# A change to a kernel

A Trainium2 kernel in raw Bass. Each change is traced through the code before it is run; then its result is given, and at the end why.

## The inputs

From the reference program:

~~~python
D_MODEL = 1024
BATCH = 1
SEQ = 256
DEPTH = 2
CTX_LEN = 256
GRID_W = 64
N_HEADS = 8
HEAD_DIM = 64
V_DIM = 2 * HEAD_DIM
QK_W = N_HEADS * 2 * HEAD_DIM
ATTN_WIDTH = N_HEADS * V_DIM
N_FGROUPS = 4
FGROUP_DIM = 128
FOURIER_WIDTH = N_FGROUPS * FGROUP_DIM
F_OFF = 2 * QK_W + ATTN_WIDTH
G_OFF = F_OFF + FOURIER_WIDTH
IN_WIDTH = G_OFF + 2 * D_MODEL
D_FF = 2816
AXIS_DIM = HEAD_DIM // 2
ROPE_BASE = 10000.0
Q_BLOCK = 128
N_MOD = 9
EPS = 1e-6
DEPTH_2 = 1
HEAD_DIM_A = 64
WIDTH_A = D_MODEL // 2
N_HEADS_A = WIDTH_A // HEAD_DIM_A
HEAD_DIM_B = 64
WIDTH_B = D_MODEL // 2
N_HEADS_B = WIDTH_B // HEAD_DIM_B
CONV_K = 5
CHUNK = 64
N_DIR = 2
N_GROUPS = 4
EXPERTS_PER_GROUP = 8
N_EXPERTS = N_GROUPS * EXPERTS_PER_GROUP
TOP_K = 2
D_EXPERT = D_MODEL // 4
N_MOD_2 = 6
NEG_INF = -1e30
SPLIT_WIDTHS = (3 * WIDTH_A, WIDTH_A, 2 * N_DIR * N_HEADS_A,
                2 * WIDTH_B, WIDTH_B, WIDTH_B, 2 * N_DIR * N_HEADS_B, 2 * D_MODEL)
D_IN = sum(SPLIT_WIDTHS)
def setup_inputs(seed=0):
    out = dict(first_inputs(seed))
    for name, value in second_inputs(seed + 1).items():
        if name != "x":
            out[name + "_2"] = value
    return out
def setup_inputs(seed=0):
    import zlib
    import numpy as np
    out = dict(_drawn_inputs(seed))
    spreads = {}
    factors = {'b_mod': 3.855,
     'b_gate': 8.0,
     'lam_params': 3.078,
     'subln_g': 2.938,
     'ada_b_2': 4.746,
     'norm_mix_g_2': 8.0,
     'norm_ffn_g_2': 8.0,
     'gdn_norm_g_2': 8.0,
     'mlstm_i_bias_2': 64.0,
     'mlstm_f_bias_2': 3.054,
     'mlstm_norm_g_2': 64.0,
     'final_norm_g_2': 8.107}
    for name, (base, spread) in spreads.items():
        noise = np.random.default_rng([zlib.crc32(name.encode()), seed]).standard_normal(out[name].shape)
        drawn = base * np.exp(spread * noise) if base else spread * noise
        out[name] = __import__('jax').numpy.asarray(drawn.astype(out[name].dtype))
    for name, factor in factors.items():
        out[name] = (out[name] * factor).astype(out[name].dtype)
    return out
~~~

## The kernel

This version passes the check below. Parts that the changes do not touch are left out, as marked.

~~~python
import itertools
import math
from contextlib import ExitStack
import numpy as np
import concourse.bass as bass
from concourse import mybir
ALU = mybir.AluOpType
ACT = mybir.ActivationFunctionType
AX = mybir.AxisListType
F32 = mybir.dt.float32
F32R = mybir.dt.float32r
D = 1024
# ... lines 13 to 87 left out
HELD = {"ffn": (6, 7), "mix": (5, 6, 7)}
AHEAD = {"ffn": 3, "in": 2, "gate": 2}
LAT = [(0, 256)]
BOTH = [(0, 256), (256, 512)]
class Ring:
    def __init__(self, tiles, book, known, name, held=None):
        self.tiles, self.book, self.known, self.name = tiles, book, known, name
        self.held, self.i = [held] * len(tiles), 0
    def take(self, *event):
        b = self.i
        self.i = (b + 1) % len(self.tiles)
        old, self.held[b] = self.held[b], event
        self.book[(self.name,) + event] = b
        return self.tiles[b], old
    def of(self, *event):
        return self.tiles[self.known[(self.name,) + event] if self.known else 0]
class Tally:
    def __init__(self, sem, book):
        self.sem, self.book, self.n = sem, book, 0
    def inc(self, *event, by=1):
        self.n += by
        if event:
            self.mark(*event)
        return self.sem, by
    def mark(self, *event):
        assert event not in self.book, event
        self.book[event] = (self.sem.name, self.n)
    def now(self):
        return self.sem, self.n
# ... lines 117 to 119 left out
        for load in loads:
            conds = [2] if load[0] == "ada" else [0, 1]
            self.steps += [(load, c, q, c == conds[0] and q == 0, c == conds[-1] and q == 3) for c in conds for q in range(4)]
    def take(self, n):
        new, self.steps = self.steps[:n], self.steps[n:]
        return new
# ... lines 126 to 153 left out
        for load in loads:
# ... lines 155 to 171 left out
MAIN = 32
# ... lines 173 to 264 left out
def program(nc, ws, cols_d, c0_d, c1_d, c2_d, c3_d, eup_d, edn_d, out_d, known):
    with ExitStack() as ctx:
        book = {}
        def sb(name, shape):
            return ctx.enter_context(nc.sbuf_tensor(name, shape, F32))
# ... lines 270 to 274 left out
        def at(*event):
            name, value = known[event] if known else ("columns_in", 1)
            return sems[name], value
# ... lines 278 to 283 left out
        out_stored = tally("out_stored")
        slot_full = [tally(f"slot{i}_full") for i in range(SLOTS)]
        unit_full = [tally(f"unit{i}_full") for i in range(UNITS)]
        sums = tally("psum_sum_done")
        moved = tally("pe_reordered")
# ... lines 289 to 294 left out
        masks = tally("pool_masks")
        mirrored = tally("pool_mirrored")
        X = sb("X", [128, 8, 512])
        wr = [sb(f"wr{i}", [128, SLOTW]) for i in range(SLOTS)]
        arena = (nc.sbuf_base + 31) // 32 * 32
        U = sb("U", [128, 8, 512])
        BIG = sb("BIG", [128, 24576])
        CA = sb("CA", [128, 2048])
        extra_ids = ctx.enter_context(nc.sbuf_tensor("extra_ids", [128, 48], mybir.dt.uint32))
        CC = sb("CC", [128, NC0])
        K = sb("K", [128, NCOL])
        M = sb("M", [128, 2, 2, 72])
        M2 = sb("M2", [128, 48])
        SC = sb("SC", [128, 3, 8])
        AB = sb("AB", [128, 2, 8])
        GT = sb("GT", [128, 2, 8])
        rs_at = (nc.sbuf_base + 31) // 32 * 32
        RS = sb("RS", [128, 512])
        st = sb("st", [128, 64])
        eps = sb("eps", [128, 1])
        acc_at = (nc.sbuf_base + 31) // 32 * 32
        ACC = sb("acc", [128, 1024])
        acc = [ACC[:, 0:512], ACC[:, 512:1024]]
        ROT = sb("rot", [128, 2048])
        rot_tiles = [ROT[:, 512 * i:512 * i + 512] for i in range(4)]
        ps_tiles = [ctx.enter_context(nc.psum_tensor(f"ps{i}", [128, 512], F32)) for i in range(7)]
        NB = ctx.enter_context(nc.psum_tensor("nb", [128, 512], F32))
# ... lines 322 to 324 left out
        psum = Ring(ps_tiles, book, known, "psum")
        rot = Ring(rot_tiles, book, known, "rot")
        off = [0]
# ... lines 328 to 337 left out
        def col(k, i=0, n=None):
            o, w = COLS[k]
            return K[:, o + i:o + (w if n is None else i + n)]
        ident, ones, bones = CC[:, 0:128], CC[:, 128:256], CC[:, 256:384]
# ... lines 342 to 351 left out
        def weights(load):
            return wr[slot_of[load]][:, 0:width(load)]
# ... lines 354 to 408 left out
                e.tensor_tensor(lv, raw_tile(sp.units[n]), hv.bitcast(F32), ALU.subtract).then_inc(*low_done.inc("low", event))
# ... lines 410 to 415 left out
        def transp(e, out, in_):
            k = in_.shape[0]
            return e.transpose(out, in_, CC[0:k, 0:k])
# ... lines 419 to 548 left out
        def dve_first_norm(e, name, segs, gain, scale, sp):
            def scaled(k):
                u, old = u_tiles.take("u", name, k)
                if old:
                    e.wait_ge(*at(*old))
                if k == 0:
                    e.wait_ge(*at("spread", name))
                e.tensor_tensor(u[:, :], X[:, k, :], NB[:, :], ALU.mult).then_inc(*dve.inc("scaled", name, k))
            def low(k):
# ... lines 558 to 584 left out
            dve_gains(e, segs, gain, scale, slice(4, 8))
            dve.mark("gains", 1)
            for k in range(4, 8):
# ... lines 588 to 594 stand in the diff
                    e.wait_ge(*at("stats", stats_before[prev]))
            else:
                q, old = rot.take("square sum", prev, k) if k < 7 else rot.take("stats", prev)
                if old:
# ... lines 599 to 606 stand in the diff
            e.wait_ge(*at("square", prev, k))
            if k == 1:
                e.wait_ge(*at("square", prev, 0))
            else:
                e.wait_ge(*at("square sum", prev, k - 1))
# ... lines 612 to 625 left out
        def pe_means(e, prev, T, nb_free):
            e.wait_ge(*at("scaled", nb_free, 7))
            e.wait_ge(*at("square sum", prev, 6))
            e.matmul(NB[:, 0:T], ones, RS[:, 0:T], start=True, stop=False, skip_group_check=True)
            e.wait_ge(*at("square", prev, 7))
            e.matmul(NB[:, 0:T], ones, rot.of("stats", prev)[:, 0:T], start=False, stop=True, skip_group_check=True).then_inc(
                *sums.inc("stats", prev))
            sums.mark("stats", prev, 0)
        def act_inverse_root(e, name, prev, T):
            e.wait_ge(*at("stats", prev))
            e.activation(NB[:, 0:T], NB[:, 0:T], ACT.Ln, scale=1.0 / D, bias=eps[:, :]).then_inc(*act.inc())
            e.wait_ge(*act.now())
            e.activation(NB[:, 0:T], NB[:, 0:T], ACT.Exp, scale=-0.5).then_inc(*act.inc("spread", name))
        def dve_gains(e, segs, gain, scale, ks=slice(0, 8)):
            nseg = len(segs)
            e.wait_ge(*dve.now())
            e.scalar_tensor_tensor(out=AB[:, 0:nseg, ks], in0=scale[:, :, ks], scalar=1.0,
                                   in1=gain[:, ks].unsqueeze(1).to_broadcast([128, nseg, ks.stop - ks.start]), op0=ALU.add,
                                   op1=ALU.mult).then_inc(*dve.inc())
        def act_square_half(e, prev, k, c):
            event = ("square sum", prev, k) if k < 7 else ("stats", prev)
# ... lines 647 to 711 left out
        def act_turn(e, name, prev, shift, sp):
            held = HELD[prev[0]]
# ... lines 714 to 737 left out
        def dve_turn(e, name, prev, segs, gain, scale, shift, sp, add):
            held = HELD[prev[0]]
# ... lines 740 to 800 left out
        def pe_first_halves(e, name, first, means, between):
# ... lines 802 to 825 left out
            between()
# ... lines 827 to 847 stand in the diff
                    dve.mark("u", name, k)
        def pe_pair_means(e, name, prev):
            e.wait_ge(*at("scaled", prev[:3], 7))
            e.wait_ge(*at("square sum", prev, 6))
# ... lines 852 to 877 left out
        def dve_norm_pair(e, name, first_gain, gain, scale):
# ... lines 879 to 882 left out
            for k in range(8):
                e.tensor_tensor(U[:, k, 0:256], X[:, k, 0:256], RS[:, 256:512], ALU.mult).then_inc(*dve.inc("scaled", name, k))
        def dve_first_block_out(e, first_gain, i):
            if i == 0:
                e.wait_ge(*at("first spread", "nmix"))
# ... lines 888 to 893 stand in the diff
                i = e.scalar_tensor_tensor(out=X[:, j, lo:hi], in0=b[:, lo:hi], scalar=gate[:, c, j:j + 1],
                                           in1=X[:, j, lo:hi], op0=ALU.mult, op1=ALU.add)
                i.then_inc(*dve.inc())
            dve.mark("x", name, j)
# ... lines 898 to 912 left out
        def pe_ffn(e, l, f, prev, segs, nb_free):
# ... lines 914 to 921 left out
            first = []
# ... lines 923 to 960 left out
            for half in range(2):
# ... lines 962 to 972 left out
                held = HELD["ffn"] if half and halves else ()
# ... lines 974 to 1005 left out
        def act_ffn(e, l, f, prev, segs, last_gain=None):
# ... lines 1007 to 1045 left out
        def dve_ffn(e, l, f, prev, segs, add=None):
# ... lines 1047 to 1118 left out
        ss = CA[:, 1408:1920].rearrange("p (a b) -> p a b", b=256)
# ... lines 1120 to 1196 left out
            def turn(n):
                h, s = jobs[n]
                nkt = 4 if s == 0 else 2
                for qb in range(2):
                    b, old = psum.take("aT", l, n, qb)
                    if old:
                        e.wait_ge(*at(*old))
                    e.wait_ge(*at("a", l, n, qb))
                    for k in range(nkt):
                        i = transp(e, b[:, k * 128:k * 128 + 128], PA[(n % 3) * 2 + qb][:, k * 128:k * 128 + 128])
                    i.then_inc(*moved.inc("a turned", l, n, qb))
# ... lines 1208 to 1579 left out
                e.tensor_tensor(ga[:, 0:T], ga[:, 0:T], SIDE[:, j, 0:T], ALU.add).then_inc(*dve.inc("both", l, j))
                e.wait_ge(*at("merged high", l, j))
                e.tensor_tensor(MGL[j][:, 0:T], ga[:, 0:T], MGH[:, j, 0:T].bitcast(F32), ALU.subtract).then_inc(*dve.inc("merged", l, j))
# ... lines 1583 to 1594 left out
        off[0] = 0
# ... lines 1596 to 1604 left out
        INV = big(4096, 32, 128)
# ... lines 1606 to 1617 left out
        terms = [BIG[:, uv_at + 2048 + 256 * i:uv_at + 2304 + 256 * i] for i in range(2)]
        expo_tiles = [BIG[:, uv_at + 2560 + 512 * i:uv_at + 3072 + 512 * i] for i in range(3)]
        solution = oaT.rearrange("p f t -> p (f t)")
        turned = [blocks, system]
# ... lines 1622 to 1626 left out
        CTE = CA[:, 1608:1992].rearrange("p (t x) -> p t x", t=2)
        CTB = CA[:, 1352:1608].rearrange("p (t a x) -> p t a x", t=2, a=2)
# ... lines 1629 to 1643 left out
        ym = BIG[:, uv_at + 2048:uv_at + 4096].rearrange("p (k t) -> p k t", t=256)
        gb = X[:, :, 256:512]
        vau = vtok.rearrange("p t (h e) -> p t h e", e=128)
        m2 = M2[:, :].rearrange("p (a c k) -> p a c k", c=1, k=8)
# ... lines 1648 to 1771 left out
        def row_all(e, out, parts, dr, h, first=False, last=True):
# ... lines 1773 to 1784 left out
        def act_row_high(e, tag, parts, src, p=slice(0, 64)):
            e.copy(parts[p, :], src[p, :]).then_inc(*act.inc("row high", tag))
        def dve_row_low(e, tag, parts, src, p=slice(0, 64)):
# ... lines 1788 to 1814 left out
                    e.tensor_tensor(dst[:, 2 * f + dr, :], psum.of("scaled", tag, f)[:, dr * 256:dr * 256 + 256], src[:, f, :],
                                    ALU.mult).then_inc(*dve.inc())
# ... lines 1817 to 2092 left out
            filler = itertools.chain(*[pe_conv_steps(e, "mlstm", n) for n in range(4, 8)])
# ... lines 2094 to 2674 left out
        def act_mlstm(e):
# ... lines 2676 to 2678 left out
            for h in range(8):
# ... lines 2680 to 2684 left out
                for dr in range(2):
                    for tt in range(2):
                        o = dr * 256 + tt * 128
                        e.activation(r[:, o:o + 128], b[:, o:o + 128], ACT.Exp,
                                     bias=CTB[:, tt, 0, 32 * dr + h:32 * dr + h + 1]).then_inc(*act.inc())
# ... lines 2690 to 2722 left out
        def dve_mlstm(e):
# ... lines 2724 to 2779 left out
            for f in range(4):
                centre(f)
                if f < 3:
# ... lines 2783 to 2825 stand in the diff
        PT = [over(f"PT{i}", 4096 + 22016 + 256 * i, [128, 256]) for i in range(2)]
# ... lines 2827 to 2831 left out
        off[0] = 0
# ... lines 2833 to 2841 left out
        logit = small(2, 36)
# ... lines 2843 to 2846 left out
        picks, cmb, posn, pm, beyond, place = (small(2, 32) for _ in range(6))
        count, extra, upto, before = (small(32) for _ in range(4))
        ca, cb = small(2, 1), small(2, 1)
# ... lines 2850 to 2856 stand in the diff
        t64 = RS[:, 128:192].rearrange("p (a e) -> p a e", e=32)
        acc_bank = [ps_tiles[i] for i in range(4)]
        up_psum = Ring([ps_tiles[4], ps_tiles[5]], book, known, "up psum")
        work_psum = Ring([ps_tiles[6], NB], book, known, "work psum")
        act_rot = Ring(rot_tiles, book, known, "act rot")
        eloads = expert_loads()
        last = [(len(loads) + i) % SLOTS for i in range(SLOTS)]
# ... lines 2864 to 2897 stand in the diff
                load = eloads[i]
                kind, n, h = load
                if n >= MAIN:
                    continue
# ... lines 2902 to 2909 stand in the diff
            for load in eloads:
                kind, n, h = load
                if n < MAIN:
                    continue
                e.wait_ge(*at(*free_with[load]))
                src = eup_d.rearrange("r (h w) -> (r h) w", h=2) if kind == "eup" else edn_d
# ... lines 2916 to 2920 left out
        def step(e, i):
            i.then_inc(*dve.inc())
            e.wait_ge(*dve.now())
# ... lines 2924 to 2943 left out
        def dve_pick_weights(e):
# ... lines 2945 to 2950 left out
            step(e, e.tensor_tensor(w2, w1, ex, ALU.mult))
            e.tensor_tensor(wsum, o1, w1.to_broadcast([128, 2, 8]), ALU.mult).then_inc(*dve.inc())
            step(e, e.tensor_tensor(t8, o2, w2.to_broadcast([128, 2, 8]), ALU.mult))
# ... lines 2954 to 2965 stand in the diff
            e.tensor_tensor(t4, g, m1.to_broadcast([128, 2, 4]), ALU.subtract).then_inc(*dve.inc("group exponents"))
            step(e, e.tensor_tensor(t32, groups(logit[:, :, 4:36]), of_group(gs), ALU.mult))
            step(e, e.tensor_reduce(ing, t32.rearrange("p t g i -> p t i g"), AX.X, ALU.add))
            dve_first_max(e, o1, ing, v1, g8, 8, t8, m2_)
            step(e, e.scalar_tensor_tensor(out=rest, in0=o1, scalar=-3.0e38, in1=ing, op0=ALU.mult, op1=ALU.add))
            dve_first_max(e, o2, rest, v2, g8, 8, t8, m2_)
            e.tensor_tensor(ex, v2, v1, ALU.subtract).then_inc(*dve.inc("runner up"))
# ... lines 2973 to 2993 stand in the diff
            step(e, e.tensor_reduce(extra.unsqueeze(2), more, AX.X, ALU.add))
            step(e, e.tensor_tensor_scan(upto, extra, extra, 0.0, ALU.add, ALU.bypass))
# ... lines 2996 to 3018 left out
            for tt in range(2):
                step(e, e.tensor_scalar(RS[:, :], iota, ca[:, tt, :], None, ALU.is_equal))
                for n in range(4):
                    c = 128 * QUADS.index(("beyond", n))
                    e.scalar_tensor_tensor(out=PM[:, tt, c:c + 128], in0=iota[:, 128 * n:128 * n + 128], scalar=cb[:, tt, :],
                                           in1=RS[:, 128 * n:128 * n + 128], op0=ALU.is_equal, op1=ALU.add).then_inc(*dve.inc())
                e.wait_ge(*dve.now())
# ... lines 3026 to 3077 stand in the diff
            b, old = work_psum.take("collected", g, n)
            if old:
# ... lines 3080 to 3088 stand in the diff
                    for part in (UTL, UTH):
                        i = e.matmul(b[:, o:o + 256], part[:, 2 * tt + k // 4, (k % 4) * 128:(k % 4) * 128 + 128],
# ... lines 3091 to 3102 stand in the diff
                e.wait_ge(*at(*old))
            if g == 0:
                e.wait_ge(*at("combine"))
            for a in range(2):
                rows = slot_rows(2 * g + a)
                for tt in range(2):
                    i = e.matmul(b[:, 32 * a:32 * a + 32], rows[tt], cmb[:, tt, :], start=tt == 0, stop=tt == 1, skip_group_check=True)
            i.then_inc(*sums.inc("slot weight sums", g))
# ... lines 3111 to 3115 left out
                e.tensor_tensor(t64[:, a, :], b[:, a, :], own[:, n, :] if kind == "first" else theirs[:, n, :], ALU.mult).then_inc(
                    *dve.inc())
# ... lines 3118 to 3162 left out
        def pe_return(e, p):
# ... lines 3164 to 3175 left out
                sums.mark("returned", p)
# ... lines 3177 to 3189 stand in the diff
                pe_up(e, b, 1)
# ... lines 3191 to 3218 left out
        def act_out(e, n):
            for h in range(2):
                e.wait_ge(*at("down", n, h))
                if n:
                    e.wait_ge(*at("returned", n - 1))
# ... lines 3224 to 3246 stand in the diff
            for j in range(8):
                e.wait_ge(*at("square", "moe", j))
                i = e.matmul(NB[:, 0:256], ones, squares[j], start=j == 0, stop=j == 7, skip_group_check=True)
            i.then_inc(*sums.inc("stats", "moe"))
# ... lines 3251 to 3255 left out
        def dve_out(e, n):
            for h in range(2):
                b = work_psum.of("out low", n, h)
                e.wait_ge(*at("out high", n, h))
                e.tensor_tensor(OL[:, 512 * h:512 * h + 512], b[:, :], OH[:, 512 * h:512 * h + 512].bitcast(F32),
                                ALU.subtract).then_inc(*dve.inc("out low", n, h))
        def dve_experts(e):
            for g in range(FOURS // 2):
                a, b = 2 * g, 2 * g + 1
# ... lines 3265 to 3280 stand in the diff
            e.dma_start(K[:, :], cols_d).then_inc(*columns_in.inc("columns", by=16))
            e.dma_start(CC[:, :], c0_d).then_inc(*ident_in.inc("ident", by=16))
            o = 128 * 4096
            for n, load in enumerate(loads):
# ... lines 3285 to 3293 left out
                if n >= SLOTS:
                    e.wait_ge(*at("slot free", loads[n - SLOTS]))
                e.dma_start(weights(load), ws[o:o + 128 * width(load)].rearrange("(p w) -> p w", p=128)).then_inc(
                    *slot_full[n % SLOTS].inc("loaded", load, by=16))
                o += 128 * width(load)
            sp_expert_loads(e)
# ... lines 3300 to 3306 stand in the diff
            pe_begin(e)
# ... lines 3308 to 3310 left out
            pe_ffn(e, 1, 0, ("ffn", 0, 1, 1), BOTH, ("ffn", 0, 1))
# ... lines 3312 to 3318 stand in the diff
        @block.scalar
        def _(e):
# ... lines 3321 to 3324 left out
            act_ffn(e, 1, 0, ("ffn", 0, 1, 1), BOTH)
# ... lines 3326 to 3332 stand in the diff
        @block.vector
        def _(e):
# ... lines 3335 to 3338 left out
            add = dve_ffn(e, 1, 0, ("ffn", 0, 1, 1), BOTH, add)
# ... lines 3340 to 3346 stand in the diff
        @block.gpsimd
        def _(e):
# ... lines 3349 to 3354 stand in the diff
    return np.ascontiguousarray(v.reshape(-1, 128).T)
# ... lines 3356 to 3408 left out
def columns(I):
# ... lines 3410 to 3413 left out
    def rows(v):
        r = np.zeros((64, 1), np.float32)
        r[0:8, 0], r[32:40, 0] = v[0], v[1]
        return r
# ... lines 3418 to 3437 left out
    low = [zero, zero, rows(I["mlstm_f_bias_2"][0]), -one]
# ... lines 3439 to 3441 left out
def kernel(**inputs):
    import concourse.bacc as _bacc
    from concourse.bass_utils import run_bass_kernel_spmd as _run
    I = {k: np.asarray(v) for k, v in inputs.items()}
# ... lines 3446 to 3450 left out
    known = None
    for _ in range(2):
        nc = _bacc.Bacc("TRN2", target_bir_lowering=False, num_devices=1, dynamic_dma_scratch_size=4096)
        ws = nc.dram_tensor("ws", (WORDS,), F32, kind="ExternalInput").ap()
        aps = {k: nc.dram_tensor(k, v.shape, F32, kind="ExternalInput").ap() for k, v in small.items()}
        out = nc.dram_tensor("out", (128, 2048), F32, kind="ExternalOutput").ap()
        known, loads = program(nc, ws, aps["cols"], aps["c0"], aps["c1"], aps["c2"], aps["c3"], aps["eup"],
# ... lines 3458 to 3468 left out
~~~

## The check

Each version is built for the chip and then run in the instruction-level simulator with its race detector on. The run must end, and the outputs must be finite and agree with the reference within bounds. A version can fail by a data race, a semaphore race, a deadlock, NaN or inf, wrong values, a read of memory that it has not written, or a refusal by the build. The simulator fills memory that was never written with NaN and refuses most reads of bytes that still belong to an earlier tile. The race detector takes semaphore waits and drains, with what follows from them, as order. Queue order serves between TensorE's matmuls and transposes, except in the row-tile case below; on another engine it does not order a compute instruction's write after an earlier compute instruction's read, whatever the distance. It also counts as data races, when nothing orders them, two engines on one PSUM bank and 32-partition quadrant, reads included; two matmuls from different row tiles of one tiling mode into one bank and quadrant; and two Pool instructions in which different Q7 cores both read or both write the same 16 partitions, the cores being counted from each operand's start partition. A wait on an engine's compute instruction covers its earlier compute instructions. Most reads of SBUF or PSUM bytes last written under another tensor's name are refused, padding included.

## Change 1, to the kernel above

~~~diff
--- before.py
+++ after.py
@@ -588,7 +588,8 @@
                 low(k)
         root, rinv = st[:, 48:52], st[:, 52:56]
         u_tiles = Ring([BIG[:, 8192 + 512 * i:8704 + 512 * i] for i in range(4)], book, known, "u tiles")
-        def act_square(e, prev, k, T, gain=None):
+        def act_square(e, prev, k, T, gain=None, x=None):
+            x = X[:, k, :] if x is None else x
             if k == 0:
                 q = RS
                 if prev in stats_before:
@@ -599,8 +600,8 @@
                     e.wait_ge(*at(*old))
             e.wait_ge(*at("x", prev, k))
             if gain is not None:
-                e.activation(q[:, T:2 * T], X[:, k, 0:T], ACT.Square, scale=gain[:, k:k + 1]).then_inc(*act.inc())
-            e.activation(q[:, 0:T], X[:, k, 0:T], ACT.Square).then_inc(*act.inc("square", prev, k))
+                e.activation(q[:, T:2 * T], x[:, 0:T], ACT.Square, scale=gain[:, k:k + 1]).then_inc(*act.inc())
+            e.activation(q[:, 0:T], x[:, 0:T], ACT.Square).then_inc(*act.inc("square", prev, k))
         def act_root_table(e):
             e.activation(st[:, 56:57], eps[:, :], ACT.Sqrt).then_inc(*act.inc())
         def dve_square_sum(e, prev, k, T):
@@ -827,21 +828,10 @@
             for g in range(4):
                 for k in range(8):
                     part(g, 1, k)
-        def act_norm_u(e, name, prev, shift):
-            act_inverse_root(e, name, prev, 256)
-            for k in range(8):
-                e.wait_ge(*at("scaled", name, k))
-                e.activation(U[:, k, 0:256], U[:, k, 0:256], ACT.Identity, bias=shift[:, 0, k:k + 1],
-                             scale=AB[:, 0, k:k + 1]).then_inc(*act.inc("u", name, k))
-        def dve_norm_u(e, name, gain, scale):
-            dve_gains(e, LAT, gain, scale)
-            e.wait_ge(*at("spread", name))
-            for k in range(8):
-                e.tensor_tensor(U[:, k, 0:256], X[:, k, 0:256], NB[:, 0:256], ALU.mult).then_inc(*dve.inc("scaled", name, k))
         def dve_last_norm(e, name, gain):
             e.wait_ge(*at("spread", name))
             for k in range(8):
-                i = e.scalar_tensor_tensor(out=U[:, k, 0:256], in0=X[:, k, 0:256], scalar=gain[:, k:k + 1], in1=NB[:, 0:256],
+                i = e.scalar_tensor_tensor(out=XN[:, k, :], in0=XN[:, k, :], scalar=gain[:, k:k + 1], in1=NB[:, 0:256],
                                            op0=ALU.mult, op1=ALU.mult)
                 i.then_inc(*dve.inc())
                 if k in (3, 5, 7):
@@ -888,6 +878,8 @@
             for k in (2 * i, 2 * i + 1):
                 e.scalar_tensor_tensor(out=X[:, k, 0:256], in0=X[:, k, 0:256], scalar=first_gain[:, k:k + 1],
                                        in1=NB[:, 0:256], op0=ALU.mult, op1=ALU.mult).then_inc(*dve.inc())
+            if i == 3:
+                dve.mark("first block out")
             yield
         def dve_add_x(e, name, j, b, gate, segs):
             for c, (lo, hi) in enumerate(segs):
@@ -2783,43 +2775,132 @@
                     ratios(f + 1)
                 dve_gate_a(e, 4 + f)
                 scale(f)
+        XN = U[:, 0:4, :].rearrange("p a (b t) -> p (a b) t", b=2)
+        xt_bank = ps_tiles[0:4]
+        tail_psum = Ring(ps_tiles[4:7], book, known, "tail psum")
+        router_w = weights(("router",)).rearrange("p (k n) -> p k n", k=8)
+        router_terms = ACC[:, 600:888].rearrange("p (k n) -> p k n", k=8)
+        router_shift, router_sum = ACC[:, 960:996], ACC[:, 888:924]
+        row_logits = RS[0:36, 256:512]
+        token_root = st[:, 60:62]
+        ffn_shift = m2[:, 3]
         def pe_merge(e):
             for j in range(8):
                 pe_branch(e, 1, j)
-            for c in range(2):
-                load = ("wout2", c)
+            tail_psum.held[:] = psum.held[4:7]
+            def out(j, ks):
+                load = ("wout2", j // 4)
                 w = weights(load).rearrange("p (k n) -> p k n", k=8)
-                e.wait_ge(*at("loaded", load))
-                for q in range(4):
-                    j = 4 * c + q
-                    b, old = psum.take("x", "mix2", j)
+                if ks[0] == 0:
+                    b, old = tail_psum.take("x", "mix2", j)
                     if old:
                         e.wait_ge(*at(*old))
-                    for k in range(8):
-                        if j == 0:
-                            e.wait_ge(*at("merged 2", k))
-                        i = e.matmul(b[:, 0:256], w[:, k, q * 128:q * 128 + 128], ym[:, k, :], start=k == 0, stop=k == 7,
-                                     skip_group_check=True)
+                    if j % 4 == 0:
+                        e.wait_ge(*at("loaded", load))
+                    out.bank = b
+                for k in ks:
+                    if j == 0:
+                        e.wait_ge(*at("merged 2", k))
+                    i = e.matmul(out.bank[:, 0:256], w[:, k, j % 4 * 128:j % 4 * 128 + 128], ym[:, k, :], start=k == 0, stop=k == 7,
+                                 skip_group_check=True)
+                if ks[-1] == 7:
                     i.then_inc(*sums.inc("out 2", j))
-                sums.mark("slot free", load)
+                    if j % 4 == 3:
+                        sums.mark("slot free", load)
+            def turn(j):
+                e.wait_ge(*at("x", "mix2", j))
+                for tt in range(2):
+                    x = 2 * tt + j // 4
+                    if j % 4 == 0 and psum.held[x]:
+                        e.wait_ge(*at(*psum.held[x]))
+                    i = transp(e, xt_bank[x][:, j % 4 * 128:j % 4 * 128 + 128], XN[:, j, tt * 128:tt * 128 + 128])
+                    if j % 4 == 3:
+                        i.then_inc(*moved.inc("x turned", x))
+            def rows(j):
+                if j == 0:
+                    e.wait_ge(*at("router gains"))
+                    e.wait_ge(*at("first block out"))
+                i = e.matmul(NB[0:36, 0:256], router_w[:, j, :], XN[:, j, :], start=j == 0, stop=j == 5, skip_group_check=True)
+                if j == 5:
+                    i.then_inc(*sums.inc("router rows"))
+            def logits(j, tt, b):
+                return e.matmul(b[:, 64 * tt:64 * tt + 36], XN[:, j, tt * 128:tt * 128 + 128], router_w[:, j, :], start=False,
+                                stop=j == 7, skip_group_check=True)
+            def token_sums(q, b, first):
+                for t in range(2):
+                    i = e.matmul(b[:, t:t + 1], q[:, t * 128:t * 128 + 128], ones[:, 0:1], start=first and t == 0, stop=not first,
+                                 skip_group_check=True)
+                return i
+            for j in range(7):
+                out(j, range(8))
+                if j == 1:
+                    b, old = tail_psum.take("router shift")
+                    if old:
+                        e.wait_ge(*at(*old))
+                    e.wait_ge(*at("router terms"))
+                    e.matmul(b[:, 0:36], ones, router_sum, start=True, stop=True, skip_group_check=True).then_inc(
+                        *sums.inc("router shift sums"))
+                if j:
+                    turn(j - 1)
+                    rows(j - 1)
+            out(7, range(6))
+            lg, old = tail_psum.take("logits")
+            e.wait_ge(*at(*old))
+            e.wait_ge(*at("logit rows"))
+            for tt in range(2):
+                e.matmul(lg[:, 64 * tt:64 * tt + 36], row_logits[:, 128 * tt:128 * tt + 128], CC[0:36, 0:36], start=tt == 0, stop=False,
+                         skip_group_check=True)
+            turn(6)
+            for tt in range(2):
+                logits(6, tt, lg)
+            ss, old = tail_psum.take("token sums")
+            e.wait_ge(*at(*old))
+            e.wait_ge(*at("square sum", "mix2", 6))
+            token_sums(RS, ss, True)
+            out(7, range(6, 8))
+            e.wait_ge(*at("x", "mix2", 7))
+            logits(7, 0, lg)
+            e.wait_ge(*at("square", "mix2", 7))
+            token_sums(rot.of("stats", "mix2"), ss, False).then_inc(*sums.inc("stats", "mix2"))
+            logits(7, 1, lg).then_inc(*sums.inc("logits"))
+            sums.mark("slot free", ("router",))
+            turn(7)
         def act_merge(e):
             act_log_exp(e)
             for j in range(8):
-                act_square(e, "mix2", j, 256)
+                act_square(e, "mix2", j, 256, x=XN[:, j, :])
+        def dve_new_x(e, name, j, b, gate, x):
+            e.scalar_tensor_tensor(out=XN[:, j, :], in0=b, scalar=gate[:, 0, j:j + 1], in1=x, op0=ALU.mult, op1=ALU.add).then_inc(
+                *dve.inc("x", name, j))
         def dve_merge(e):
+            dve_gains(e, LAT, col("nffn"), m2[:, 4])
             for j in range(8):
                 e.wait_ge(*at("branch proj", 1, j))
                 e.tensor_tensor(gb[:, j, :], psum.of("branch", 1, j)[:, 0:256], gb[:, j, :], ALU.mult).then_inc(
                     *dve.inc("branch", 1, j))
                 e.wait_ge(*dve.now())
                 e.tensor_tensor(ym[:, j, :], ym[:, j, :], gb[:, j, :], ALU.add).then_inc(*dve.inc("merged 2", j))
+            e.wait_ge(*at("loaded", ("router",)))
+            e.tensor_tensor(router_terms, router_w, ffn_shift[:, 0, :].unsqueeze(2).to_broadcast([128, 8, 36]), ALU.mult).then_inc(
+                *dve.inc())
+            e.wait_ge(*dve.now())
+            e.tensor_reduce(router_sum.unsqueeze(2), router_terms.rearrange("p k n -> p n k"), AX.X, ALU.add).then_inc(
+                *dve.inc("router terms"))
+            e.tensor_tensor(router_w, router_w, AB[:, 0, :].unsqueeze(2).to_broadcast([128, 8, 36]), ALU.mult).then_inc(
+                *dve.inc("router gains"))
             for j in range(8):
                 if j > 1:
                     dve_square_sum(e, "mix2", j - 1, 256)
+                if j == 3:
+                    e.wait_ge(*at("router shift sums"))
+                    e.tensor_copy(router_shift, tail_psum.of("router shift")[:, 0:36]).then_inc(*dve.inc("router shift"))
+                if j == 7:
+                    e.wait_ge(*at("router rows"))
+                    e.tensor_copy(row_logits, NB[0:36, 0:256]).then_inc(*dve.inc("logit rows"))
                 e.wait_ge(*at("out 2", j))
-                dve_add_x(e, "mix2", j, psum.of("x", "mix2", j), m2[:, 2], LAT)
+                dve_new_x(e, "mix2", j, tail_psum.of("x", "mix2", j)[:, 0:256], m2[:, 2], X[:, j, 0:256])
         XG = [BIG[:, 8192 + 2048 * i:10240 + 2048 * i].rearrange("p (k n) -> p k n", k=8) for i in range(2)]
-        row_logits = RS[0:36, 0:256]
+        TOK = BIG[:, 8192:10240].rearrange("p (x n) -> p x n", x=4)
         UTH, UTL = over("UTH", 4096 + 12288, [128, 4, 512]), over("UTL", 4096 + 14336, [128, 4, 512])
         PM = over("PM", 4096 + 18432, [128, 2, 128 * FOURS])
         actT = [BIG[:, 21504 + 256 * i:21760 + 256 * i].rearrange("p (k n) -> p k n", k=2) for i in range(2)]
@@ -2850,7 +2931,7 @@
         theirs = small(4, 32)
         cw = small(FOURS)
         ids = small(16)
-        assert off[0] <= 1024, off[0]
+        assert off[0] <= 960, off[0]
         t512, u512 = [BIG[:, o:o + 512].rearrange("p (j e) -> p j e", e=32) for o in (23552, 24064)]
         more = BIG[:, 23552:23776].rearrange("p (e j) -> p e j", j=7)
         t128 = RS[:, 0:128].rearrange("p (a e) -> p a e", e=32)
@@ -2864,34 +2945,30 @@
         wr_half = [(wr[last[i]][:, UNIT * h:UNIT * h + UNIT], ("slot free", loads[i - 4])) for i in range(4) for h in range(2)]
         places = [(wr[last[3]][:, UNIT:2 * UNIT], ("slot free", loads[-5]))]
         places += [(BIG[:, o:o + UNIT], ("mlstm out", 3)) for o in (0, 2048, 4096, 6144, 10240)]
+        places.append((U[:, 4:8, :].rearrange("p a b -> p (a b)"), ("mlstm out", 3)))
         places += wr_half[0:2]
         places.append((BIG[:, 16384:16384 + UNIT], ("branch proj", 1, 7)))
-        places.append((X[:, :, 256:512], ("merged 2", 7)))
+        places.append((X[:, 0:4, :].rearrange("p a b -> p (a b)"), ("x", "mix2", 3)))
         places.append((ROT[:, :], ("stats", "mix2")))
         places += wr_half[2:5]
         places.append((BIG[:, 21504:21504 + UNIT], ("slot free", loads[-2])))
         places += wr_half[5:7]
-        places += [(U[:, 4 * i:4 * i + 4, :].rearrange("p a b -> p (a b)"), ("u turned", 3)) for i in range(2)]
+        places.append((X[:, 4:8, :].rearrange("p a b -> p (a b)"), ("x", "mix2", 7)))
         assert len(places) == UNITS
-        in_x, once = 9, (5, 10, 14)
-        late = {10: 15, 14: 15}
+        once = (5, 11, 15)
+        late = {10: 13, 11: 18, 17: 18.5}
         place_of, free_with = {}, {}
         free = [(m, place[1]) for m, place in enumerate(places)]
         for load in eloads:
-            m = next(i for i, (x, event) in enumerate(free) if load[1] < MAIN or x != in_x)
-            place_of[load], free_with[load] = free.pop(m)
+            place_of[load], free_with[load] = free.pop(0)
             if place_of[load] not in once:
                 free.append((place_of[load], ("slot free", load)))
         issue_order = sorted(range(len(eloads)), key=lambda i: (late.get(i, i), i in late))
         def up_weights(n, h, k):
             t = places[place_of["eup", n, h]][0]
-            if place_of["eup", n, h] == in_x:
-                return t[:, 2 * k:2 * k + 2, :]
             return t.rearrange("p (k f) -> p k f", k=4)[:, k, :]
         def down_weights(n, q, h):
             t = places[place_of["edn", n, 0]][0]
-            if place_of["edn", n, 0] == in_x:
-                return t[:, 4 * q + 2 * h:4 * q + 2 * h + 2, :]
             return t.rearrange("p (q d) -> p q d", q=2)[:, q, 512 * h:512 * h + 512]
         def sp_expert_loads(e):
             for i in issue_order:
@@ -2902,8 +2979,6 @@
                 e.wait_ge(*at(*free_with[load]))
                 m = place_of[load]
                 src = eup_d[128 * n:128 * n + 128, UNIT * h:UNIT * h + UNIT] if kind == "eup" else edn_d[128 * n:128 * n + 128, :]
-                if m == in_x:
-                    src = src.rearrange("p (a b) -> p a b", b=256)
                 e.dma_start(places[m][0], src).then_inc(*unit_full[m].inc("loaded", load, by=16))
         def pool_expert_loads(e):
             e.wait_ge(*at("extra experts"))
@@ -2954,12 +3029,14 @@
             step(e, e.tensor_tensor(wsum, wsum, t8, ALU.add))
             e.tensor_tensor(groups(cmb), by_group(wsum), of_group(gs), ALU.mult).then_inc(*dve.inc("combine"))
         def dve_router(e):
-            e.wait_ge(*at("router sums"))
-            e.tensor_copy(row_logits, psum.of("router rows")[0:36, 0:256]).then_inc(*dve.inc("router rows"))
-            b = psum.of("router")
             e.wait_ge(*at("consts3"))
-            e.wait_ge(*at("router turned"))
-            e.tensor_copy(logit, b[:, 0:128].rearrange("p (t n) -> p t n", t=2)[:, :, 0:36]).then_inc(*dve.inc("router"))
+            e.wait_ge(*at("token roots"))
+            e.wait_ge(*at("logits"))
+            b = tail_psum.of("logits")
+            for tt in range(2):
+                e.scalar_tensor_tensor(out=logit[:, tt, :], in0=b[:, 64 * tt:64 * tt + 36], scalar=token_root[:, tt:tt + 1],
+                                       in1=router_shift, op0=ALU.mult, op1=ALU.add).then_inc(*dve.inc())
+            dve.mark("router")
             e.wait_ge(*dve.now())
             g = logit[:, :, 0:4]
             dve_first_max(e, gs, g, m1, g4, 4, t4, m2_)
@@ -2973,21 +3050,18 @@
             step(e, e.tensor_tensor(t8, o1, o2, ALU.add))
             e.tensor_tensor(groups(picks), by_group(t8), of_group(gs), ALU.mult).then_inc(*dve.inc("picks"))
             e.wait_ge(*dve.now())
-            for x in range(4):
-                e.wait_ge(*at("by token", x))
-                e.tensor_tensor(UTL[:, x, :], psum.of("by token low", x)[:, :], UTH[:, x, :].bitcast(F32), ALU.subtract).then_inc(
-                    *dve.inc("by token low", x))
             e.wait_ge(*at("place sums"))
-            b = psum.of("places")
-            e.tensor_copy(posn, b[:, 0:64].rearrange("p (t n) -> p t n", t=2)).then_inc(*dve.inc())
-            step(e, e.tensor_copy(count, b[:, 64:96]))
-            dve.mark("places")
-            step(e, e.scalar_tensor_tensor(out=pm, in0=posn, scalar=1.0, in1=picks, op0=ALU.add, op1=ALU.mult))
+            step(e, e.scalar_tensor_tensor(out=pm, in0=ps_tiles[5][:, 0:64].rearrange("p (t n) -> p t n", t=2), scalar=1.0, in1=picks,
+                                           op0=ALU.add, op1=ALU.mult))
             for n in range(8):
                 dve_slot_rows(e, n)
                 if n == 1:
                     dve.mark("slot rows", 0)
                     dve_pick_weights(e)
+                    e.tensor_copy(posn, ps_tiles[5][:, 0:64].rearrange("p (t n) -> p t n", t=2)).then_inc(*dve.inc())
+                    e.wait_ge(*at("count sums"))
+                    step(e, e.tensor_copy(count, ps_tiles[6][:, 0:32]))
+                    dve.mark("places")
             dve_slot_weights(e, 0)
             step(e, e.tensor_tensor(more, count.unsqueeze(2).to_broadcast([128, 32, 7]), crow.unsqueeze(1).to_broadcast([128, 32, 7]),
                                     ALU.is_gt))
@@ -3026,52 +3100,34 @@
             for g in range(1, FOURS // 2):
                 dve.mark("slot rows", g)
         def act_router(e):
-            for x in range(4):
-                e.wait_ge(*at("u turned", x))
-                e.copy(UTH[:, x, :], psum.of("by token low", x)[:, :]).then_inc(*act.inc("by token", x))
+            e.wait_ge(*at("stats", "mix2"))
+            e.activation(st[:, 58:60], tail_psum.of("token sums")[:, 0:2], ACT.Ln, scale=1.0 / D, bias=eps[:, :]).then_inc(*act.inc())
+            e.wait_ge(*act.now())
+            e.activation(token_root, st[:, 58:60], ACT.Exp, scale=-0.5).then_inc(*act.inc("token roots"))
+            e.wait_ge(*act.now())
+            for x in (0, 2, 1, 3):
+                e.wait_ge(*at("x turned", x))
+                e.activation(TOK[:, x, :], xt_bank[x][:, :], ACT.Identity, scale=token_root[:, x // 2:x // 2 + 1]).then_inc(*act.inc())
+                e.wait_ge(*act.now())
+                e.copy(UTH[:, x, :], TOK[:, x, :]).then_inc(*act.inc("by token", x))
             e.wait_ge(*at("group exponents"))
             e.activation(ex4, t4, ACT.Exp).then_inc(*act.inc())
             e.wait_ge(*at("runner up"))
             e.activation(ex, ex, ACT.Exp).then_inc(*act.inc("runner up exp"))
+        def pool_router(e):
+            for x in (0, 2, 1, 3):
+                e.wait_ge(*at("by token", x))
+                e.tensor_tensor(UTL[:, x, :], TOK[:, x, :], UTH[:, x, :].bitcast(F32), ALU.subtract).then_inc(
+                    *masks.inc("by token low", x))
         def pe_router(e):
-            load = ("router",)
-            w = weights(load).rearrange("p (k n) -> p k n", k=8)
-            b, old = psum.take("router rows")
-            if old:
-                e.wait_ge(*at(*old))
-            e.wait_ge(*at("loaded", load))
-            for k in range(8):
-                e.wait_ge(*at("u", "nffn", k))
-                i = e.matmul(b[0:36, 0:256], w[:, k, :], U[:, k, 0:256], start=k == 0, stop=k == 7, skip_group_check=True)
-            i.then_inc(*sums.inc("router sums"))
-            sums.mark("slot free", load)
-            def by_token(x):
-                tt, h = x // 2, x % 2
-                b, old = psum.take("by token low", x)
-                if old:
-                    e.wait_ge(*at(*old))
-                for k in range(4):
-                    i = transp(e, b[:, k * 128:k * 128 + 128], U[:, 4 * h + k, tt * 128:tt * 128 + 128])
-                i.then_inc(*moved.inc("u turned", x))
-            by_token(0)
-            b, old = psum.take("router")
-            if old:
-                e.wait_ge(*at(*old))
-            e.wait_ge(*at("router rows"))
-            for tt in range(2):
-                i = transp(e, b[:, 64 * tt:64 * tt + 36], row_logits[:, 128 * tt:128 * tt + 128])
-            i.then_inc(*moved.inc("router turned"))
-            for x in range(1, 4):
-                by_token(x)
-            b, old = psum.take("places")
-            if old:
-                e.wait_ge(*at(*old))
+            b, c = ps_tiles[5], ps_tiles[6]
             e.wait_ge(*at("picks"))
             e.matmul(b[:, 0:64], tri, picks.rearrange("p t n -> p (t n)"), start=True, stop=False, skip_group_check=True)
-            e.matmul(b[:, 32:64], ones, picks[:, 0, :], start=False, stop=True, skip_group_check=True)
-            e.matmul(b[:, 64:96], ones, picks[:, 0, :], start=True, stop=False, skip_group_check=True)
-            i = e.matmul(b[:, 64:96], ones, picks[:, 1, :], start=False, stop=True, skip_group_check=True)
-            i.then_inc(*sums.inc("place sums"))
+            e.matmul(b[:, 32:64], ones, picks[:, 0, :], start=False, stop=True, skip_group_check=True).then_inc(
+                *sums.inc("place sums"))
+            e.matmul(c[:, 0:32], ones, picks[:, 0, :], start=True, stop=False, skip_group_check=True)
+            e.matmul(c[:, 0:32], ones, picks[:, 1, :], start=False, stop=True, skip_group_check=True).then_inc(
+                *sums.inc("count sums"))
         def slot_rows(p):
             return [PM[:, tt, 128 * p:128 * p + 128].bitcast(F32) for tt in range(2)]
         def pe_collect(e, g, n):
@@ -3080,9 +3136,8 @@
                 e.wait_ge(*at(*old))
             if n == 0:
                 e.wait_ge(*at("slot rows", g))
-            if g == 0 and n == 0:
-                e.wait_ge(*at("by token", 3))
-                e.wait_ge(*at("by token low", 3))
+            if g == 0 and n % 2 == 0:
+                e.wait_ge(*at("by token low", 2 + n // 2))
             for k in (2 * n, 2 * n + 1):
                 o = 256 * (k % 2)
                 for tt in range(2):
@@ -3091,12 +3146,19 @@
                                      PM[:, tt, 256 * g:256 * g + 256], start=tt == 0 and part is UTL, stop=tt == 1 and part is UTH,
                                      skip_group_check=True)
             i.then_inc(*sums.inc("collect", g, n))
-        def collected(e, tally, g, n, copy):
+        def act_to_experts(e, to, t, k):
+            return e.activation(to, t, ACT.Identity, bias=ffn_shift[:, 0, k:k + 1], scale=AB[:, 0, k:k + 1])
+        def dve_to_experts(e, to, t, k):
+            return e.tensor_scalar(to, t, AB[:, 0, k:k + 1], ffn_shift[:, 0, k:k + 1], ALU.mult, ALU.add)
+        def collected(e, tally, g, n, scaled):
             if n < 2 and g >= 2:
                 e.wait_ge(*at("up", 2 * (g - 2) + 1))
             e.wait_ge(*at("collect", g, n))
-            copy(XG[g % 2][:, 2 * n:2 * n + 2, :], work_psum.of("collected", g, n).rearrange("p (k t) -> p k t", k=2)).then_inc(
-                *tally.inc("collected", g, n))
+            b = work_psum.of("collected", g, n)
+            for i in range(2):
+                k = 2 * n + i
+                scaled(e, XG[g % 2][:, k, :], b[:, 256 * i:256 * i + 256], k).then_inc(*tally.inc())
+            tally.mark("collected", g, n)
         def pe_slot_weights(e, g):
             b, old = work_psum.take("slot weights", g)
             if old:
@@ -3177,13 +3239,16 @@
             else:
                 i.then_inc(*sums.inc("returned", p))
         def pe_experts(e):
-            for n in range(4):
-                pe_collect(e, 0, n)
-            pe_slot_weights(e, 0)
+            pe_collect(e, 0, 0)
+            pe_collect(e, 0, 1)
             for g in range(FOURS // 2):
                 a, b = 2 * g, 2 * g + 1
                 pe_up(e, a, 0)
                 pe_up(e, b, 0)
+                if g == 0:
+                    pe_collect(e, 0, 2)
+                    pe_collect(e, 0, 3)
+                    pe_slot_weights(e, 0)
                 pe_up(e, a, 1)
                 if g:
                     pe_return(e, a - 1)
@@ -3224,23 +3289,23 @@
                 e.copy(OH[:, 512 * h:512 * h + 512], work_psum.of("out low", n, h)[:, :]).then_inc(*act.inc("out high", n, h))
         def act_experts(e):
             for n in range(4):
-                collected(e, act, 0, n, e.copy)
+                collected(e, act, 0, n, act_to_experts)
             for g in range(FOURS // 2):
                 a, b = 2 * g, 2 * g + 1
                 act_silu(e, a)
                 act_silu(e, b)
                 act_turned(e, a)
                 if g < FOURS // 2 - 1:
-                    collected(e, act, g + 1, 0, e.copy)
+                    collected(e, act, g + 1, 0, act_to_experts)
                 act_out(e, a)
                 act_turned(e, b)
                 if g < FOURS // 2 - 1:
-                    collected(e, act, g + 1, 2, e.copy)
+                    collected(e, act, g + 1, 2, act_to_experts)
                 act_out(e, b)
             act_log_exp(e)
             for j in range(8):
                 e.wait_ge(*at("x", "moe", j))
-                e.activation(squares[j], X[:, j, 0:256], ACT.Square).then_inc(*act.inc("square", "moe", j))
+                e.activation(squares[j], XN[:, j, :], ACT.Square).then_inc(*act.inc("square", "moe", j))
         squares = [(BIG[:, 8192 + 256 * j:8448 + 256 * j]) for j in range(8)]
         def pe_last_stats(e):
             e.wait_ge(*at("out low", FOURS - 1, 1))
@@ -3265,16 +3330,16 @@
                 dve_act(e, a)
                 dve_act(e, b)
                 if g < FOURS // 2 - 1:
-                    collected(e, dve, g + 1, 1, e.tensor_copy)
+                    collected(e, dve, g + 1, 1, dve_to_experts)
                 dve_out(e, a)
                 if g < FOURS // 2 - 1:
-                    collected(e, dve, g + 1, 3, e.tensor_copy)
+                    collected(e, dve, g + 1, 3, dve_to_experts)
                     dve_slot_weights(e, g + 1)
                 dve_out(e, b)
             for j in range(8):
                 if j % 2 == 0:
                     e.wait_ge(*at("all returned", j // 2))
-                dve_add_x(e, "moe", j, acc_bank[j // 2][:, (j % 2) * 256:(j % 2) * 256 + 256], m2[:, 5], LAT)
+                dve_new_x(e, "moe", j, acc_bank[j // 2][:, (j % 2) * 256:(j % 2) * 256 + 256], m2[:, 5], XN[:, j, :])
         block = ctx.enter_context(nc.Block())
         @block.sync
         def _(e):
@@ -3300,7 +3365,7 @@
             for k, n in ((3, 4), (5, 2), (7, 2)):
                 e.wait_ge(*at("u", "fin2", k))
                 s = slice(k + 1 - n, k + 1)
-                e.dma_start(out_d.rearrange("p (k t) -> p k t", k=8)[:, s, :], U[:, s, 0:256]).then_inc(*out_stored.inc(by=16))
+                e.dma_start(out_d.rearrange("p (k t) -> p k t", k=8)[:, s, :], XN[:, s, :]).then_inc(*out_stored.inc(by=16))
             e.wait_ge(*out_stored.now())
         @block.tensor
         def _(e):
@@ -3312,7 +3377,6 @@
             pe_mixer(e, 1, ("ffn", 1, 0, 1), ("ffn", 1, 0))
             pe_ffn(e, 1, 1, ("mix", 1), LAT, ("mix", 1))
             pe_second(e, ("ffn", 1, 1, 1))
-            pe_means(e, "mix2", 256, "nmix")
             pe_router(e)
             pe_experts(e)
             pe_last_stats(e)
@@ -3326,7 +3390,6 @@
             act_mixer(e, 1, ("ffn", 1, 0, 1))
             act_ffn(e, 1, 1, ("mix", 1), LAT, col("fin"))
             act_second(e, ("ffn", 1, 1, 1))
-            act_norm_u(e, "nffn", "mix2", m2[:, 3])
             act_router(e)
             act_experts(e)
             act_inverse_root(e, "fin2", "moe", 256)
@@ -3340,7 +3403,6 @@
             dve_mixer(e, 1, ("ffn", 1, 0, 1), add)
             dve_ffn(e, 1, 1, ("mix", 1), LAT)
             dve_second(e, ("ffn", 1, 1, 1))
-            dve_norm_u(e, "nffn", col("nffn"), m2[:, 4])
             dve_router(e)
             dve_experts(e)
             dve_last_norm(e, "fin2", col("fin2"))
@@ -3349,6 +3411,7 @@
             for l in range(2):
                 pool_mirror(e, l)
             pool_second(e)
+            pool_router(e)
             pool_expert_loads(e)
     return book, loads
 def colv(v):
~~~

### Trace

1. Hunks in order.
- `act_square` takes an operand `x`.
- `act_norm_u` and `dve_norm_u` go; `dve_last_norm` works in place on `XN`.
- `dve.mark("first block out")` is added.
- Merge: `XN` lies over U rows 0-3, x is transposed into ps0-3, `tail_psum` rings ps4-6, router rows go into NB, and router terms and shift go into ACC 600:996.
- `TOK` is BIG 8192:10240; the `small` limit is 960.
- Weight `places` are remapped.
- `dve_router` reads ps4, ps5 and ps6 and marks "slot rows", "places" and others.
- `act_router` makes TOK and UTH; `pool_router` makes UTL; `pe_router` writes ps5 and ps6.
- `pe_collect` has a new wait, `collected` applies scale and shift, and `pe_experts` is reordered.
- The tail calls follow.

2. `tail_psum` (ps4, ps5, ps6) run by hand. x0 takes ps4, x1 ps5, "router shift" ps6, x2 ps4, x3 ps5, x4 ps6, x5 ps4, x6 ps5, x7 ps6, "logits" ps4, "token sums" ps5.
Could x4 wait for ever? Its old event is "router shift", which DVE marks at j=3 after "router shift sums". PE issues that sum after `out(1)`, and its own wait, "router terms", stands before the DVE loop. It closes.

3. Is there a cycle at the end of the merge? DVE at j=7 waits for "router rows". `rows(5)` is issued at PE trip j=6 and needs x5, which DVE wrote two trips earlier. PE then waits for "logit rows", which DVE gives at j=7 before it waits for "out 2" 7. `out(7, range(6, 8))` needs only "square sum" 6, and DVE issues that at the head of j=7. No cycle.

4. Accumulation bits. In `lg`, `start=tt == 0` clears the bank, and columns 64:100 are then overwritten because their bits are clear; later matmuls add. In `ss`, t=0 starts and t=1 overwrites its own column. The Trainium skill's PSUM page states this rule: a matmul without the first flag overwrites where the bit is clear and adds where it is set. `out(7)` stays open on ps6 while others use ps4 and ps5, so no bits are lost.

5. ACC spaces. `router_terms` 600:888 is 288 = 8*36 words, the sum is 888:924, and the shift is 960:996, beyond the asserted 960. Small tiles may fall on 600:960. PE's read of `router_sum` is behind DVE's wait for "router shift sums", so DVE's later writes there follow it.

6. XN over U. `XN[:, j, :]` is written after "out 2" j, which stands behind every `pe_branch`. Release of U rows 4-7 at ("mlstm out", 3) depends on readers in lines left out, so nothing is concluded there. X rows 0-3 are released at x3: `X[:, j, 0:256]` for j up to 3 has been read, and the gate half `gb` was read before the loop. That holds.

7. Operand legality. `pool_router` reads TOK and UTH and writes UTL, all in SBUF, so Pool meets no PSUM operand. The `scalar_tensor_tensor` in `dve_router` has one PSUM tensor, `b`, and `router_shift` in SBUF. The `pm` instruction reads ps5 and `picks`, again one PSUM input. `row_logits` copies from NB partitions 0-35. None is refused by a stated rule.

8. Now ps5 and ps6 in the router. `pe_router` writes `c = ps_tiles[6]`, columns 0:32, and increments "count sums". Who reads them, and when? In `dve_router`, for n=1:
`dve.mark("slot rows", 0)`
`dve_pick_weights(e)`
`e.tensor_copy(posn, ps_tiles[5]...)`
`e.wait_ge(*at("count sums"))`
`step(e, e.tensor_copy(count, ps_tiles[6][:, 0:32]))`
`dve.mark("places")`.
`mark` records the tally's value at that point, so "slot rows" 0 is reached before the pick weights and before both PSUM reads.

9. Which instruction next writes ps6? `work_psum = Ring([ps_tiles[6], NB], ...)` is built without `held`, so `pe_collect(e, 0, 0)` takes ps6 with `old` None. Its waits are all printed: `at("slot rows", 0)` and `at("by token low", 2)`. Neither is "places". Its first matmul has `start=tt == 0 and part is UTL`, so it clears the bank's bits and writes columns 0:256, over the counts.
Does the token wait help? Pool needs only "by token" from ACT, which needs the transposes and token roots, and nothing after "slot rows" 0 on DVE. So PE's write to ps6 and DVE's read of ps6 have no order between them. The removed form copied the counts before any slot row, so "slot rows" covered the read then. DVE still has `dve_pick_weights`, several stepped instructions, before its copy, while PE may begin at once.
This is both a write against an unfinished read and two engines on one bank and quadrant. The skill's PSUM page says an unguarded pair like this raises a collision error and does not stall.

10. ps5 likewise: `posn` is copied after "slot rows" 0, and `up_psum` holds ps4 and ps5. `pe_up` also waits for collected tiles, but its lines are left out and a "places" wait there cannot be seen. No claim is made.

11. TOK against XG. `XG[0]` is BIG 8192:10240, the same bytes as TOK. For n=1, `collected` on ACT writes k=2,3, BIG 8704:9216, which is TOK x=1. Pool reads x in order 0, 2, 1, 3. `pe_collect` waits only for even n: "by token low" 2 covers x=0 and x=2. Collect (0,1) adds no wait, and ACT waits only for "collect" 0,1.
So Pool's read of TOK x=1 is not ordered before ACT's write. For n=2 and n=3 the wait for "by token low" 3 covers everything. For n=0 the target is x=0, which is covered. This is a second unordered pair, of small risk in time but with no wait behind it.

12. NB: collect (0,1) takes NB, last read by DVE's `row_logits` copy, which precedes "logit rows" and then "picks", both waited for by PE. Clean.

13. Weighing: no cycle or illegal operand is seen in the printed lines. The first fault expected is PE's collect (0,0) into ps6 against DVE's later read of the counts; its waits are fully printed and omit "places". The overlap of TOK with XG[0] follows. Wrong counts could result too, but the race would be reported first. Forecast: a data race.

Verdict before the run: it fails with a data race (chance of passing: 6 in 100).

### Result

The version failed with a data race.

~~~text
PsumBankConflict: PSUM bank conflict (core 0): DVE READ(ps6) and the earlier PE WRITE(ps6) both use PSUM bank 6, partitions 0-31, and nothing orders them: the earlier instruction is PE instruction #11949 and engine DVE is only synchronized with PE instructions through #11941.
Prior Instruction I-14373 :  PE Matmult out=[dt.float32@ps6_set+256:[[512, 128], [1, 256]]] in=[dt.float32r@PM_93_set+1536:[[3072, 128], [1, 256]], dt.float32r@UTH_91_set+1152:[[2048, 128], [1, 128]]] start_tensor_calc=False stop_tensor_calc=True tile_size=(128, 128) tile_position=(0, 0)  update:S[psum_sum_done]++1
Current Instruction I-24151 : DVE TensorCopy wait:S[psum_sum_done]>=859 out=[dt.float32@acc_set+656:[[1024, 128], [1, 32]]] in=[dt.float32@ps6_set:[[512, 128], [1, 32]]]  update:S[dve_results]++1
~~~

## Trying a fix

Steps 8 and 9 found this fault. The DVE TensorCopy at acc+656 is the `count` copy from `ps6`; PE #11949, a matmul on `UTH`, belongs to the collect that reuses `ps6`, while DVE knows PE only through #11941. PE must wait for "places". Step 11's unordered pair on `TOK` x=1 needs a wait too.

~~~diff
--- before.py
+++ after.py
@@ -3137,4 +3137,6 @@
             if n == 0:
                 e.wait_ge(*at("slot rows", g))
+            if g == 0 and n == 0:
+                e.wait_ge(*at("places"))
             if g == 0 and n % 2 == 0:
                 e.wait_ge(*at("by token low", 2 + n // 2))
@@ -3154,4 +3156,6 @@
             if n < 2 and g >= 2:
                 e.wait_ge(*at("up", 2 * (g - 2) + 1))
+            if g == 0 and n == 1:
+                e.wait_ge(*at("by token low", 1))
             e.wait_ge(*at("collect", g, n))
             b = work_psum.of("collected", g, n)
~~~

"places" is marked after both PSUM copies, so PE's wait covers `ps6` and, through PE order, `ps5` before `pe_up`. DVE reaches it with "count sums", issued earlier in `pe_router`, so no cycle appears. ACT's wait for "by token low" 1 protects `TOK` x=1; Pool needs only ACT's finished router work. No space is added. The remaining risk is a hidden second fault in the remapped weight places or in left-out readers. Chance of passing: 66 in 100.

The patched version passed the check.

The pass bears out the missing order on the counts' bank; the patched version was not run on a chip. It cures the fault: "places" is marked at the counts' copy. PE's first collect can no longer overlap `dve_pick_weights`; the version before the change left that overlap open too. Copying `posn` and `count` ahead of `dve.mark("slot rows", 0)` would be another mend, which was not run; a copy after the mark, even ahead of `dve_pick_weights`, would still not be covered by PE's wait for "slot rows" 0. ACT's wait for "by token low" 1 orders step 11's pair, but no run tested that hunk alone.

## Why change 1 failed

The rule comes from the check's text and the Trainium skill's PSUM page: two engines on one bank and quadrant must be ordered, reads included, whichever columns they touch. Before the change the counts were copied before any slot row, so PE's wait for "slot rows" 0 covered that read.

A chip could be harmed, depending on timing: colliding accesses raise an error without stalling, and collect also overwrites columns 0:32, where the counts lie (not run).

The trace in hindsight. The forecast was right, and steps 8 and 9 decided it. One false phrase, step 3: "needs only "square sum" 6". PE reaches that matmul also after "logit rows", x5 and x6; all come no later than DVE's j = 7 before "out 2" 7, so there is still no cycle.

Step 11's second race was real by the code, though no run reports it: `XG[0]` columns 512:1024 are `TOK` x = 1. Step 10 left ps5 open for want of printed lines; in the patched version PE waits for "places" before any `pe_up`, which settles the `posn` read. Step 6 on U rows 4-7 rested on left-out lines.

To carry over. When a result stays in PSUM for a later copy, check that the event releasing the bank's next writer is marked after that copy, above all where a fresh ring starts on the bank with nothing held.
